# A change to a kernel

A Trainium2 kernel in raw Bass. Each change is traced through the code before it is run; then its result is given, and at the end why.

## The inputs

From the reference program:

~~~python
D_MODEL = 1024
BATCH = 1
SEQ = 512
DEPTH = 2
HEAD_DIM = 64
N_HEADS_A = D_MODEL // (2 * HEAD_DIM)
N_HEADS_B = D_MODEL // (2 * HEAD_DIM)
N_HEADS_C = D_MODEL // (2 * HEAD_DIM)
A_WIDTH = N_HEADS_A * HEAD_DIM
B_WIDTH = N_HEADS_B * HEAD_DIM
HYB_IN = 3 * A_WIDTH + 3 * B_WIDTH + N_HEADS_B
DIFF_QK = 2 * N_HEADS_C * HEAD_DIM
DIFF_V = N_HEADS_C * 2 * HEAD_DIM
D_FF = 2816
CONV_WIDTH = 3
ROPE_THETA = 10000.0
DILATED_PATTERNS = ((128, 1), (512, 4), (2048, 16))
BLOCK_Q = 128
NORM_EPS = 1e-6
SUBLN_EPS = 1e-5
N_EVEN = (DEPTH + 1) // 2
N_ODD = DEPTH // 2
D_MIX = D_MODEL
W_CONV = D_MIX // 4
W_GLA = D_MIX // 4
W_MLA = D_MIX // 4
W_CFM = D_MIX // 4
SC_WIDTH = 3
GLA_HEADS = 4
GLA_DV = W_GLA // GLA_HEADS
GLA_DK = GLA_DV // 2
GLA_LOWRANK = 16
GLA_TAU = 16.0
GLA_CHUNK = 64
MLA_HEADS = 4
MLA_V_DIM = W_MLA // MLA_HEADS
MLA_NOPE = 64
MLA_ROPE = 32
MLA_Q_RANK = 256
MLA_KV_RANK = 128
ROPE_BASE = 10000.0
Q_BLOCK = 128
CFM_WIDTH = 31
FFN_CONV_WIDTH = 3
def setup_inputs(seed=0):
    out = dict(first_inputs(seed))
    for name, value in second_inputs(seed + 1).items():
        if name != "x":
            out[name + "_2"] = value
    return out
def setup_inputs(seed=0):
    import zlib
    import numpy as np
    out = dict(_drawn_inputs(seed))
    spreads = {}
    factors = {'diff_subln': 3.844,
     'ffn_conv_b': 6.098,
     'b_gla_a_2': 8.0,
     'g_gla_head_2': 8.0,
     'g_mla_q_2': 8.0,
     'g_mla_kv_2': 7.305,
     'g_cfm_ln_2': 8.0,
     'b_cfm_ln_2': 8.0,
     'g_branch_2': 5.26}
    for name, (base, spread) in spreads.items():
        noise = np.random.default_rng([zlib.crc32(name.encode()), seed]).standard_normal(out[name].shape)
        drawn = base * np.exp(spread * noise) if base else spread * noise
        out[name] = __import__('jax').numpy.asarray(drawn.astype(out[name].dtype))
    for name, factor in factors.items():
        out[name] = (out[name] * factor).astype(out[name].dtype)
    return out
~~~

## The kernel

This version passes the check below. Parts that the changes do not touch are left out, as marked.

~~~python
import math
from contextlib import ExitStack
import concourse.bass as bass
from concourse import mybir
import numpy as np
F32 = mybir.dt.float32
F32R = mybir.dt.float32r
I32 = mybir.dt.int32
U8 = mybir.dt.uint8
ALU = mybir.AluOpType
ACT = mybir.ActivationFunctionType
P = 128
T = 512
NB = T // P
D = 1024
KD = D // P
# ... lines 17 to 19 left out
DH = 64
# ... lines 21 to 24 left out
NEG, BIG = -1e30, 3e38
# ... lines 26 to 38 left out
GROUPS = [("hyb_in", B1_IN, W8), ("out0a", KD, KH * P), ("out0b", KD, KH * P), *ffn_groups(0),
          ("diff_in", DIFF_IN, W8), ("out1a", KD, KH * P), ("out1b", KD, KH * P), *ffn_groups(1),
          ("mix_in0", MIX_IN, W8), ("out2a", KD, KH * P), ("out2b", KD, KH * P), *ffn_groups(2),
          ("mix_in1", MIX_IN, W8), ("out3a", KD, KH * P), ("out3b", KD, KH * P), *ffn_groups(3)]
FIRST = {name: sum(t for _, t, _ in GROUPS[:n]) for n, (name, _, _) in enumerate(GROUPS)}
WIDTH = [w for _, t, w in GROUPS for _ in range(t)]
# ... lines 45 to 85 left out
class Index:
    def __init__(self, n, i=None):
        self.n, self.i, self.slot = n, i, n % 2
    def at(self, k):
        return self.n + k if self.i is None else self.n + k + 2 * self.i
    def turn(self, k=0, by=1):
        v = by * (self.n // 2 + k)
        return v if self.i is None else v + by * self.i
    def after(self, k):
        return Index(self.n + k, self.i)
# ... lines 96 to 103 left out
        self.eng, self.sem, self.n, self.i, self.per = eng, sem, 0, None, 0
# ... lines 105 to 145 left out
def allocate(nc, ctx):
    b = Buffers()
    def sb(name, shape, dtype=F32):
        return ctx.enter_context(nc.sbuf_tensor(name, shape, dtype))
# ... lines 150 to 172 left out
    b.acc = sb("acc", [P, T])
# ... lines 174 to 191 left out
    b.n_lo, _ = at(low_at, "n_lo", [P, KD, T], F32R, n)
# ... lines 193 to 200 left out
    b.heads, _ = at(arena_at, "heads", [P, 16, T], F32R)
    b.qk, n = at(arena_at, "qk", [P, 16, T])
    b.v, n = at(arena_at, "v", [P, NB, D], F32, n)
# ... lines 204 to 210 left out
    b.cpad, _ = at(arena_at, "cpad", [P, 2, T + 2 * CPAD], F32, n)
    b.gate_in, _ = at(arena_at, "gate_in", [P, 4, T], F32, mx)
    b.probs2, n = at(arena_at, "probs2", [P, 6, T], F32, mx)
    b.pt2, n = at(arena_at, "pt2", [P, 2, NB, T], F32, n)
    b.scale4, _ = at(arena_at, "scale4", [P, 4, T], F32, n)
    b.decayed, _ = at(arena_at, "decayed", [P, 2, 2, T], F32, M_GG * T)
    b.G, b.X, b.S, b.O = (ctx.enter_context(nc.psum_tensor(f"bank_{x}", [P, 2, T], F32)) for x in "GXSO")
    def sem(name):
        return ctx.enter_context(nc.semaphore(name))
# ... lines 220 to 225 left out
    b.x_squared = sem("x_squared")
# ... lines 227 to 235 left out
    b.dve_order = sem("dve_order")
    b.act_order = sem("act_order")
    b.acc_ready = sem("acc_ready")
# ... lines 239 to 253 left out
    b.moment_squared = sem("moment_squared")
# ... lines 255 to 257 left out
    b.mean_taken = sem("mean_taken")
    b.normed = sem("normed")
    b.nhi_ready = sem("nhi_ready")
    b.nlo_ready = sem("nlo_ready")
# ... lines 262 to 268 left out
    b.posted = sem("posted")
    b.turned = [sem(f"turned{k}") for k in range(2)]
    b.roped = sem("roped")
    b.scored = sem("scored")
    b.masked = sem("masked")
    b.exped = sem("exped")
    b.scaled = sem("scaled")
    b.pt_ready = sem("pt_ready")
# ... lines 277 to 282 stand in the diff
    b.fox_in = sem("fox_in")
    b.fox_rows = nc.dram_tensor("fox_rows", (8, T), F32, kind="Internal").ap()
    b.lam = sem("lam")
    b.sub_sq = sem("sub_sq")
    b.sub_rs = sem("sub_rs")
    b.sub_tmp = sem("sub_tmp")
    b.angle = sem("angle")
    b.rope2 = sem("rope2")
# ... lines 291 to 334 left out
def group_tiles(name):
    return FIRST[name], next(t for n, t, _ in GROUPS if n == name)
# ... lines 337 to 349 left out
EARLY_TILES = 8
# ... lines 351 to 380 left out
def turn_halves(sp, b, a, n):
# ... lines 382 to 389 left out
    elif a.n:
        sp.wait_ge(b.sum_done, 3)
    else:
        sp.wait_ge(b.acc_ready, 1)
# ... lines 394 to 397 left out
def load_inputs(sp, b, a, names, weights):
    done = EARLY_TILES if a.n == 0 else 0
    for m in range(done, len(a.tiles) + TURN_LAG):
# ... lines 401 to 405 left out
def load_group(sp, b, name, weights, done=0):
    g0, tiles = group_tiles(name)
    width = WIDTH[g0]
    if name.startswith("out"):
        for m in range(done, tiles):
            load_tile(sp, b, Index(g0 + m), weights, m, width)
        return
    for i, g, g_next in pairs(sp, g0 + done, tiles - done):
        load_tile(sp, b, g, weights, 2 * i + done, width)
        load_tile(sp, b, g_next, weights, 2 * i + done + 1, width)
    if (tiles - done) % 2:
        load_tile(sp, b, Index(g0 + tiles - 1), weights, tiles - 1, width)
def split_lo(pool, b, g, width):
    pool.wait_ge(b.hi_ready, g.at(1))
    wait(pool, b.gemm_done, place_free(g))
    w = columns_of(g, width)
    pool.tensor_tensor(b.wlo[:, g.slot, w], b.raw[:, g.slot, w], b.whi[:, g.slot, w], ALU.subtract).then_inc(b.lo_ready, 1)
def split_lo_dve(dve, b, g):
# ... lines 424 to 429 stand in the diff
        return
    if name == "up1a":
        pool.wait_ge(b.lo_ready, g0)
# ... lines 433 to 443 stand in the diff
        done = 3
        pool.wait_ge(b.shifted, 8 * RAMPS.index(name) + 8)
        for m in range(2):
            split_lo(pool, b, Index(g0 + m), width)
        ramp_lo(pool, b, name)
    for i, g, g_next in pairs(pool, g0 + done, tiles - done):
        split_lo(pool, b, g, width)
        split_lo(pool, b, g_next, width)
    if (tiles - done) % 2:
        split_lo(pool, b, Index(g0 + tiles - 1), width)
# ... lines 454 to 456 left out
def ramp_lo(pool, b, name):
# ... lines 458 to 461 left out
    pool.wait_ge(b.nlo_ready, NORMS[n].nhi + KD)
# ... lines 463 to 475 left out
def split_hi(act, b, g, width=None):
# ... lines 477 to 479 left out
        width = WIDTH[g.n]
# ... lines 481 to 484 left out
def take(act, b, g, dst, scale=1.0, lead=True, width=None, ramp=False):
    act.wait_ge(b.gemm_done, g.at(1))
    act.activation(dst, b.G[:, g.slot, :], ACT.Copy, scale=scale).then_inc(b.evacuated, 1)
    if ramp:
        ramp_second_hi(act, b, g.after(2))
    elif lead:
        split_hi(act, b, g.after(2), width)
def take_scaled(dve, b, g, dst, scale=1.0):
    dve.wait_ge(b.gemm_done, g.at(1))
    dve.scalar_tensor_tensor(dst, b.G[:, g.slot, :], float(scale), b.rstd[:, :], ALU.mult, ALU.mult).then_inc(b.evacuated, 1)
def gemm(pe, b, g, hi, lo, pieces, ready=None, part=None, hi_at=0, lo_at=0, half=False, start=True):
# ... lines 496 to 498 left out
    out, at = b.G[:, g.slot, :], place(g.n)
    for k in part or range(pieces):
# ... lines 501 to 505 left out
        mm = pe.matmul(out, b.wlo[:, g.slot, w], hi[:, hi_at + k, :], start=False, stop=(k == pieces - 1))
    if half:
        mm.then_inc(b.half_free, 1)
    if part is None or part[-1] == pieces - 1:
        mm.then_inc(b.gemm_done, 1)
def gemm_n(pe, b, g):
    gemm(pe, b, g, b.n_hi, b.n_lo, KD)
def first_gemms_n(pe, b, g0, nlo, q=None):
    def ready(k):
        if q is not None and k == KH:
            norm_sum(pe, b, q)
        pe.wait_ge(b.nlo_ready, nlo + k + 1)
    gemm(pe, b, Index(g0), b.n_hi, b.n_lo, KD, ready)
    gemm_n(pe, b, Index(g0 + 1))
def ramp_slice_pe(pe, b, g, k, ready):
# ... lines 521 to 523 left out
    out, w = b.G[:, g.slot, :], slice(k * P, (k + 1) * P)
# ... lines 525 to 527 left out
    pe.wait_ge(b.nlo_ready, ready)
    mm = pe.matmul(out, b.whi[:, g.slot, w], b.n_lo[:, k, :], start=False, stop=(k == KD - 1))
    if k == KH - 1:
        mm.then_inc(b.half_free, 1)
    if k == KD - 1:
        mm.then_inc(b.gemm_done, 1)
def ramp_gemms_n(pe, b, name, nlo):
    g0 = FIRST[name]
# ... lines 536 to 544 left out
    gemm(pe, b, g, b.n_hi, b.n_lo, KD, None, range(KH), start=False)
# ... lines 546 to 548 left out
def norm_sum(pe, b, q):
    pe.wait_ge(b.acc_ready, q + 1)
    if q == 0:
        pe.matmul(b.S[:, 0, :], b.k["ones"], b.acc[:, :], start=True, stop=True).then_inc(b.sum_done, 1)
    else:
        pe.matmul(b.S[:, 0, :], b.k["ones"], b.acc[:, :], start=True, stop=False)
        pe.wait_ge(b.last_ready, q)
        pe.matmul(b.S[:, 0, :], b.k["ones"], b.sq[:, 0, :], start=False, stop=True).then_inc(b.sum_done, 1)
def rms_scale_act(act, b, link, q):
    exp_and_ln(act)
    act.wait_ge(b.sum_done, q + 1)
    link(act.activation(b.rstd[:, :], b.S[:, 0, :], ACT.Ln, bias=b.eps1, scale=1.0 / D))
    act.activation(b.rstd[:, :], b.rstd[:, :], ACT.Exp, scale=-0.5).then_inc(b.rstd_ready, 1)
def exp_and_ln(act):
    act.preload_act_table_set("natural_log_exp_and_others")
def gained_hi_act(act, b, gain, k):
    act.activation(b.n_hi[:, k, :], b.h[:, k, :], ACT.Copy, scale=v_(b, gain, k)).then_inc(b.nhi_ready, 1)
def gained_lo_dve(dve, b, gain, nhi, k):
    dve.wait_ge(b.nhi_ready, nhi + k + 1)
    dve.scalar_tensor_tensor(b.n_lo[:, k, :], b.h[:, k, :], v_(b, gain, k), b.n_hi[:, k, :], ALU.mult,
                             ALU.subtract).then_inc(b.nlo_ready, 1)
# ... lines 570 to 573 left out
        self.n, self.g0, self.gain, self.bias, self.nhi, self.split = n, FIRST[group], gain, bias, nhi, split
# ... lines 575 to 577 left out
        self.before = (n // 2 + n % 2) * len(WIDE_ADDS) + n // 2 * len(NARROW_ADDS)
# ... lines 579 to 593 left out
def norm_tile_pe(pe, b, x, m):
    def first(src, start=False):
        return pe.matmul(b.O[:, 0, :], b.k["ones"], src, start=start, stop=False)
    def second(src, start=False):
        return pe.matmul(b.S[:, 1, :], b.k["ones"], src, start=start, stop=False)
    if m == 2:
        pe.wait_ge(b.part_ready, x.n + 1)
        pe.matmul(b.S[:, 0, :], b.k["ones"], b.acc[:, :], start=True, stop=True).then_inc(b.part_summed, 1)
    if x.narrow and m == 6:
        pe.wait_ge(b.shift_summed, x.added("q1"))
        first(b.acc[:, :], True)
# ... lines 605 to 607 left out
    if x.plain:
        pe.wait_ge(b.plain_summed, 6)
        pe.matmul(b.O[:, 1, :], b.k["ones"], b.mixed[:, 1], start=True, stop=False)
# ... lines 611 to 620 left out
    else:
        pe.wait_ge(b.shift_summed, x.added("q6"))
        first(b.acc[:, :], True)
        second(b.mixed[:, 0], True)
    if x.plain:
        pe.wait_ge(b.plain_squared, KD)
        pe.matmul(b.O[:, 1, :], b.k["ones"], b.rstd[:, :], start=False, stop=True)
    pe.wait_ge(b.shifted, 8 * x.n + 8)
    pe.matmul(b.O[:, 0, :], b.k["ones"], b.h[:, 7, :], start=False, stop=True).then_inc(b.first_moment, 1)
# ... lines 630 to 635 left out
def norm_tile_act(act, b, x, m):
    for ahead in x.splits(m):
        split_hi(act, b, Index(x.g0 + ahead))
    if x.plain:
# ... lines 640 to 642 left out
        act.activation(b.mixed[:, 1] if m == 0 else b.rstd[:, :], b.h[:, m, :], ACT.Square).then_inc(b.plain_squared, 1)
        act.activation(b.h[:, m, :], b.h[:, m, :], ACT.Copy, scale=v_(b, "final_norm", m)).then_inc(b.gained, 1)
    if m == 2:
        act.wait_ge(b.part_summed, x.n + 1)
        act.activation(b.mean[:, :], b.S[:, 0, :], ACT.Copy, scale=1.0 / (2 * P)).then_inc(b.shift_ready, 1)
    if m == KD - 1:
        exp_and_ln(act)
    for k in x.shifts.get(m, ()):
# ... lines 651 to 654 left out
        act.activation(square_at(b, x, k), b.h[:, k, :], ACT.Square).then_inc(b.shift_squared, 1)
CENTRED = 2
def normed_bank(b, k):
    return (b.X[:, 0, :], b.X[:, 1, :], b.O[:, 1, :], b.S[:, 1, :])[k % 4]
def norm_centre_pool(pool, b, x):
    pool.wait_ge(b.mean_taken, x.n + 1)
    for k in range(CENTRED, KD):
        h = b.h[:, k, :]
        pool.wait_ge(b.shift_squared, 8 * x.n + k + 1)
        pool.tensor_tensor(h, h, b.mean[:, :], ALU.subtract).then_inc(b.centred, 1)
# ... lines 665 to 672 stand in the diff
    act.activation(b.S[:, 0, :], b.rstd[:, :], ACT.Exp, scale=-0.5).then_inc(b.scale_ready, 1)
    def biased(k):
        if x.split:
            act.wait_ge(b.nlo_ready, x.nhi + k + 1)
        act.activation(b.h[:, k, :], normed_bank(b, k), ACT.Identity, bias=v_(b, x.bias, k)).then_inc(b.h_ready, 1)
    for k in range(KD):
        act.wait_ge(b.normed, 8 * n + k + 1)
        if x.split:
# ... lines 681 to 689 left out
def norm_tile_dve(dve, b, x, m):
    n, h = x.n, [b.h[:, k, :] for k in range(KD)]
    def add(dst, one, two, name, before=None, shifted=0, squared=0):
# ... lines 693 to 701 left out
    if m == 1:
# ... lines 703 to 705 left out
        dve.tensor_tensor(b.acc[:, :], h[0], h[1], ALU.add).then_inc(b.part_ready, 1)
# ... lines 707 to 717 left out
    acc, total = b.acc[:, :], b.mixed[:, 0]
    if x.narrow and m == 4:
        add(acc, h[2], h[3], "d3", shifted=4)
# ... lines 721 to 726 left out
    if not x.narrow and m == 3:
        add(acc, h[2], h[3], "d3", shifted=4)
# ... lines 729 to 732 left out
    if not x.narrow and m == 5:
        add(acc, acc, h[4], "d4", "d3", shifted=5)
        add(total, total, square_at(b, x, 4), "q4", "q3", squared=5)
    if not x.narrow and m == 6:
        add(acc, acc, h[5], "d5", "d4", shifted=6)
        add(acc, acc, h[6], "d6", "d5", shifted=7)
        add(total, total, square_at(b, x, 5), "q5", "q4", squared=6)
        add(total, total, square_at(b, x, 6), "q6", "q5", squared=7)
def norm_end_dve(dve, b, x):
    n, h = x.n, [b.h[:, k, :] for k in range(KD)]
    def low(k):
        dve.wait_ge(b.nhi_ready, x.nhi + k + 1)
        dve.scalar_tensor_tensor(b.n_lo[:, k, :], normed_bank(b, k), v_(b, x.bias, k), b.n_hi[:, k, :], ALU.add,
                                 ALU.subtract).then_inc(b.nlo_ready, 1)
    dve.wait_ge(b.first_moment, n + 1)
    if x.plain:
        dve.tensor_scalar(b.mixed[:, 1], b.O[:, 1, :], EPS2 / D, EPS1 * EPS2, ALU.mult, ALU.add).then_inc(b.plain_summed, 1)
    dve.wait_ge(b.moment_squared, n + 1)
    dve.wait_ge(b.second_moment, n + 1)
    variance = dve.scalar_tensor_tensor(b.rstd[:, :], b.S[:, 1, :], 1.0 / D, b.acc[:, :], ALU.mult, ALU.subtract)
    if x.plain:
        variance.then_inc(b.plain_summed, 1)
# ... lines 755 to 760 stand in the diff
    dve.wait_ge(b.scale_ready, 2 * n + 2)
    for k in range(KD):
        if k < CENTRED:
            dve.wait_ge(b.dve_centred, CENTRED * n + k + 1)
        else:
            dve.wait_ge(b.centred, (KD - CENTRED) * n + k - CENTRED + 1)
        if k >= 4:
# ... lines 768 to 775 left out
    g0, tiles = group_tiles(name)
# ... lines 777 to 782 left out
    g0, tiles = group_tiles(name)
    width = WIDTH[g0]
# ... lines 785 to 798 left out
def products_dve(dve, b, name, alpha):
    g0, tiles = group_tiles(name)
    for i, g, g_next in pairs(dve, g0, tiles):
        for s, x in enumerate((g, g_next)):
            h = b.h[:, bass.ds(2 * i + s, 1), :].rearrange("p a t -> p (a t)")
            dve.wait_ge(b.gemm_done, x.at(1))
            dve.scalar_tensor_tensor(h, h, float(alpha), b.G[:, x.slot, :], ALU.mult, ALU.add).then_inc(b.evacuated, 1)
def squared_products_dve(dve, b, link, name, gain, nhi):
    g0, tiles = group_tiles(name)
    link(dve.memset(b.acc[:, :], 0.0))
    for k in range(tiles):
        if k == tiles - 1:
            dve.sem_inc(b.acc_ready, 1)
# ... lines 812 to 815 left out
        if k == tiles - 1:
            dve.sem_inc(b.last_ready, 1)
        else:
            link(dve.tensor_tensor(b.acc[:, :], b.acc[:, :], b.sq[:, 0, :], ALU.add))
# ... lines 820 to 822 left out
def ffn_up_pe(pe, b, name, nlo, q):
    g0, tiles = group_tiles(name)
    done = 2
    if name in RAMPS:
# ... lines 827 to 829 left out
        done = 4
    else:
        first_gemms_n(pe, b, g0, nlo, q)
    for i, g, g_next in pairs(pe, g0 + done, tiles - done):
# ... lines 834 to 836 left out
    g0, tiles = group_tiles(name)
    scaled = c0 < 2 * FC
    def chunk(g, g_next, c, j, width, width_next, ramp=False, gated=False):
# ... lines 840 to 870 left out
    g0, tiles = group_tiles(name)
# ... lines 872 to 921 left out
def ffn_dve(dve, b, link, f, gain=None, nhi=0, norm=None):
# ... lines 923 to 926 left out
    for half, tag in enumerate("ab"):
# ... lines 928 to 934 left out
        elif half == 0:
            products_dve(dve, b, f"down{f}{tag}", 1.0 if first_block else ALPHA)
        elif norm:
# ... lines 938 to 942 left out
def transpose_pe(pe, b, g, p, src):
    pe.wait_ge(b.evacuated, g.at(1))
    wait(pe, b.x_free[p.slot], p.turn())
    for j in range(NB):
        mm = pe.transpose(b.X[:, p.slot, j * P:(j + 1) * P], src[:, j * P:(j + 1) * P], b.k["ident"])
    mm.then_inc(b.posted, 1)
# ... lines 949 to 955 left out
    dve.tensor_copy(dst, b.X[:, p.slot, :].rearrange("p (j c) -> p j c", j=NB)).then_inc(b.x_free[p.slot], 1)
def rope_dve(dve, b, link, a, r, x, cos, sin):
    s = r % 2
    dve.wait_ge(b.turned[s], 64 * ((a.rope0 + r) // 2 + 1))
    link.mark(dve.tensor_tensor(x, x, cos, ALU.mult))
    link(dve.tensor_tensor(b.sq[:, s, :], b.sq[:, s, :], sin, ALU.mult))
    dve.tensor_tensor(x, x, b.sq[:, s, :], ALU.add).then_inc(b.roped, 1)
def at1(x, n):
# ... lines 964 to 975 stand in the diff
def hyb_in_act(act, b):
    for n in range(1, ATT_HYB.lead):
        split_hi(act, b, Index(ATT_HYB.g0 + n + 2))
def diff_in_act(act, b):
    for n in range(ATT_DIFF.lead):
        split_hi(act, b, Index(ATT_DIFF.g0 + n + 2))
def hyb_in_dve(dve, b, link):
# ... lines 983 to 994 left out
def forget_log_act(act, b, link):
    act.wait_ge(b.fox, 3)
    link(act.activation(forget(b, 3), forget(b, 2), ACT.Exp, scale=-1.0))
# ... lines 998 to 1013 left out
def input_take_dve(dve, b, a, n):
# ... lines 1015 to 1018 left out
    elif kind == "f":
# ... lines 1020 to 1040 left out
def inputs_pe(pe, b, a, step):
    for n, part in a.parts.get(step, ()):
        input_gemm_pe(pe, b, a, n, part)
    for n in follows(a, step):
        input_follow_pe(pe, b, a, n)
# ... lines 1046 to 1069 left out
        step = at // slices
# ... lines 1071 to 1086 left out
def count_posts(a, post, order):
    order = [x for x in order if x[0] != "in" or a.tiles[x[1]][0] == "v"]
    assert len(set(order)) == len(order) and all(kind != "v" for kind, _ in a.tiles[:a.lead - 1])
    a.in_posts = {n: post + order.index(("in", n)) for n, (kind, _) in enumerate(a.tiles) if kind == "v"}
    return order
class Attention:
    def __init__(self, n, heads, branches, causal, per_out, post):
# ... lines 1094 to 1099 left out
        self.steps = self.units + self.lag + 3
# ... lines 1101 to 1131 left out
def attention_pe(pe, b, a, taken, also=lambda step: None):
    for step in range(a.steps):
        u, w, t = step, step - a.lag - 1, step - a.lag
        if u < a.units:
            h, i = a.unit(u)
            for branch in range(a.branches):
                wait(pe, b.masked, max(a.read(u - 3 + a.branches, branch), a.masked0))
                products = a.scores(b, h, i, branch)
                for n, (q, k) in enumerate(products):
                    mm = pe.matmul(a.bank(b, u, branch)[:, 0:a.keys(i)], q, k, start=(n == 0), stop=(n == len(products) - 1))
            mm.then_inc(b.scored, 1)
        if 0 <= w < a.units and w % a.group == a.group - 1:
# ... lines 1144 to 1147 left out
            for j in range(NB):
                first = j * P if a.causal else 0
                for h in heads:
                    mm = pe.matmul(b.O[a.rows(h), (a.out0 + out) % 2, first:T], a.values(b, h, j), a.pt(b, h)[:, j, first:T],
                                   start=(j == 0), stop=(j == NB - 1), skip_group_check=True)
                    if j == NB - 1:
                        mm.then_inc(b.headed, 1)
        if 0 <= t < a.units:
# ... lines 1156 to 1159 left out
            for j in range(a.keys(i) // P):
                mm = pe.transpose(b.X[:, p.slot, j * P:(j + 1) * P], a.probs(b, t)[:, j * P:(j + 1) * P], b.k["ident"])
            mm.then_inc(b.posted, 1)
        also(step)
def attention_act(act, b, a, on_out, also=lambda step: None):
    for step in range(a.steps):
        u, t, w = step, step - a.lag, step - a.lag - 2
        if u < a.units:
            h, i = a.unit(u)
            for branch in range(a.branches):
                act.wait_ge(b.masked, a.read(u, branch))
                x, s = a.probs(b, u, branch)[:, 0:a.keys(i)], a.small(u, branch)
                ins = act.activation(x, x, ACT.Exp, bias=b.nmax[:, s:s + 1], scale=-1.0, accum_out=b.den[:, s:s + 1])
# ... lines 1173 to 1186 left out
def attention_dve(dve, b, a, link, on_out, also=lambda step: None):
    for step in range(a.steps):
# ... lines 1189 to 1196 left out
        for branch in range(a.branches):
            if u < a.units:
# ... lines 1199 to 1204 left out
                dve.tensor_tensor_reduce(out=a.probs(b, u, branch)[:, 0:n], in0=a.bank(b, u, branch)[:, 0:n],
                                         in1=a.mask(b, h, i)[:, 0:n], scale=-1.0, scalar=BIG, op0=ALU.add,
# ... lines 1207 to 1225 left out
DVE_SPLITS = FIRST["diff_in"] + 14
OUT_HYB = Halves(0, (0, KH, 2 * KH, 3 * KH))
OUT_DIFF = Halves(1, (0, KD, KH, KD + KH))
class HybridPairs:
    def __init__(self, post):
        self.n, self.pairs, self.lag, self.buffers, self.group = 0, 8, LAG[0], 3, NB
        self.units = self.pairs * NB
        self.steps = self.units + self.lag + 3
        self.g0 = FIRST["hyb_in"]
        plan_inputs(self, HYB_TILES, 4, 6, 4)
        order = []
        for step in range(self.steps):
# ... lines 1238 to 1258 left out
class DifferentialHeads:
    def __init__(self, post):
        self.n, self.heads, self.lag, self.buffers, self.group = 1, 8, LAG[1], 3, NB
        self.units = self.heads * NB
        self.steps = self.units + self.lag + 3
        self.unit0, self.scaled0, self.masked0, self.head0 = UNITS0[1], SCALED0[1], 64, HEADS0[1]
        self.g0 = FIRST["diff_in"]
        plan_inputs(self, DIFF_TILES, 4, 6, 8)
        order = []
        for step in range(self.steps):
# ... lines 1269 to 1293 left out
def hyb_scores_pe(pe, b, a, u):
# ... lines 1295 to 1298 left out
    for x in range(2):
        q, k = b.qk[a.rows(x), a.tile(o), i * P:(i + 1) * P], b.qk[a.rows(x), a.tile(o) + 4, 0:a.keys(i)]
        mm = pe.matmul(b.S[:, x, 0:a.keys(i)], q, k, start=True, stop=True)
    mm.then_inc(b.scored, 1)
def hyb_values_pe(pe, b, a, o):
# ... lines 1304 to 1306 left out
    if o >= 2:
        pe.wait_ge(b.nlo_ready, 8 + o - 1)
    for j in range(NB):
        for x in range(2):
            h = 2 * o + x
            mm = pe.matmul(b.O[a.rows(x), o % 2, j * P:T], b.v[:, j, h * DH:(h + 1) * DH], b.pt[:, x, j, j * P:T],
                           start=(j == 0), stop=(j == NB - 1), skip_group_check=True)
            if j == NB - 1:
                mm.then_inc(b.headed, 1)
def hyb_transposes_pe(pe, b, a, t):
    o, i = a.unit(t)
    for x in range(2):
# ... lines 1319 to 1321 left out
        for j in range(i + 1):
            mm = pe.transpose(b.X[:, p.slot, j * P:(j + 1) * P], b.probs[:, a.small(t, x), j * P:(j + 1) * P], b.k["ident"])
        mm.then_inc(b.posted, 1)
def hyb_attention_pe(pe, b):
    a = ATT_HYB
    for step in range(a.steps):
        u, w, t = step, step - a.lag - 1, step - a.lag
        if u < a.units:
            hyb_scores_pe(pe, b, a, u)
        if 0 <= w < a.units and w % NB == NB - 1:
# ... lines 1332 to 1342 stand in the diff
         None, x.at[0], x.at[1])
def out_part_pe(pe, b, x, m, part):
    gemm(pe, b, Index(x.b + m), b.heads, b.heads, KH,
         (lambda k: pe.wait_ge(b.nlo_ready, x.nlo + KH + k + 1)) if m == 0 else None, part, x.at[2], x.at[3])
def out_second_pe(pe, b, x):
    for m in range(2):
        out_part_pe(pe, b, x, m, range(KH - 1, KH))
    for m in range(2, KD):
        gemm(pe, b, Index(x.b + m), b.heads, b.heads, KH, None, None, x.at[2], x.at[3])
def hyb_attention_act(act, b, link):
    a, outa = ATT_HYB, FIRST["out0a"]
    for step in range(a.steps):
        u, t, w = step, step - a.lag, step - a.lag - 2
        if u < a.units:
            o, i = a.unit(u)
            for x in range(2):
# ... lines 1359 to 1361 left out
                ins = act.activation(y, y, ACT.Exp, bias=b.nmax[:, n:n + 1], scale=-1.0, accum_out=b.den[:, n:n + 1])
# ... lines 1363 to 1373 left out
        if w >= 0 and w % NB == NB - 1:
            o = w // NB
            act.wait_ge(b.headed, 2 * o + 2)
            act.activation(b.heads[:, a.tile(o), :], b.O[:, o % 2, :], ACT.Copy).then_inc(b.nhi_ready, 1)
# ... lines 1378 to 1391 left out
def out_second_act(act, b, x):
    for m in range(KD):
# ... lines 1394 to 1397 left out
        act.activation(b.sq[:, (m + 1) % 2, :], b.h[:, m, :], ACT.Square).then_inc(b.resid_squared, 1)
def hyb_attention_dve(dve, b, link):
    a, outa = ATT_HYB, FIRST["out0a"]
    for step in range(a.steps):
# ... lines 1402 to 1408 left out
        for x in range(2):
            if u < a.units:
# ... lines 1411 to 1418 left out
                dve.tensor_tensor_reduce(out=b.probs[:, n, 0:keys], in0=b.S[:, x, 0:keys], in1=a.mask(b, o, i, x)[:, 0:keys],
                                         scale=-1.0, scalar=BIG, op0=ALU.add, op1=ALU.min,
# ... lines 1421 to 1426 left out
        if w >= 0 and w % NB == NB - 1:
            o = w // NB
            dve.wait_ge(b.nhi_ready, 8 + o + 1)
            dve.tensor_tensor(b.heads[:, a.tile(o) + 4, :], b.O[:, o % 2, :], b.heads[:, a.tile(o), :],
                              ALU.subtract).then_inc(b.nlo_ready, 1)
# ... lines 1432 to 1445 left out
def residual_dve(dve, b, g, m):
    dve.wait_ge(b.gemm_done, g.n + 1)
    h = b.h[:, m, :]
    dve.tensor_tensor(h, h, b.G[:, g.slot, :], ALU.add).then_inc(b.evacuated, 1)
def out_second_dve(dve, b, link, x):
    link(dve.memset(b.acc[:, :], 0.0))
    for m in range(KD):
# ... lines 1453 to 1456 left out
        if m:
# ... lines 1458 to 1460 left out
            dve.tensor_tensor(b.acc[:, :], b.acc[:, :], b.sq[:, m % 2, :], ALU.add).then_inc(b.resid_summed, 1)
    dve.wait_ge(b.resid_summed, x.sums + KD - 1)
    dve.sem_inc(b.acc_ready, 1)
    gained_lo_dve(dve, b, x.gain, x.gained, KD - 1)
    dve.wait_ge(b.resid_squared, x.squares + KD)
    dve.sem_inc(b.last_ready, 1)
# ... lines 1467 to 1483 left out
def diff_scores_pe(pe, b, a, u):
# ... lines 1485 to 1489 left out
    for x in range(2):
        rows = slice(DH * x, DH * x + DH)
        mm = pe.matmul(b.S[:, x, 0:a.keys(i)], b.qk[rows, h, i * P:(i + 1) * P], b.qk[rows, KD + h, 0:a.keys(i)],
                       start=True, stop=True)
    mm.then_inc(b.scored, 1)
def diff_values_pe(pe, b, a, h):
# ... lines 1496 to 1498 left out
    for j in range(NB):
        mm = pe.matmul(b.O[:, h % 2, j * P:T], b.v[:, j, h * P:(h + 1) * P], b.pt[:, h % 2, j, j * P:T], start=(j == 0),
                       stop=(j == NB - 1), skip_group_check=True)
    mm.then_inc(b.headed, 1)
def diff_transposes_pe(pe, b, a, t):
# ... lines 1504 to 1507 left out
    for j in range(i + 1):
        mm = pe.transpose(b.X[:, p.slot, j * P:(j + 1) * P], b.probs[:, a.small(t, 0), j * P:(j + 1) * P], b.k["ident"])
    mm.then_inc(b.posted, 1)
# ... lines 1511 to 1515 left out
def diff_attention_pe(pe, b):
    a = ATT_DIFF
    for step in range(a.steps):
# ... lines 1519 to 1525 left out
        inputs_pe(pe, b, a, step)
# ... lines 1527 to 1529 left out
        if step == a.steps - 3:
# ... lines 1531 to 1533 left out
        if step == a.steps - 2:
            out_part_pe(pe, b, OUT_DIFF, 1, range(KH - 1))
def diff_attention_act(act, b, link):
    a = ATT_DIFF
    for step in range(a.steps):
        u, t = step, step - a.lag
        if u < a.units:
            h, i = a.unit(u)
            for x in range(2):
# ... lines 1543 to 1545 left out
                ins = act.activation(y, y, ACT.Exp, bias=b.nmax[:, n:n + 1], scale=-1.0, accum_out=b.den[:, n:n + 1])
# ... lines 1547 to 1558 left out
        if a.normed(step) is not None:
            h = a.normed(step)
            act.wait_ge(b.headed, a.head0 + h + 1)
            act.activation(b.mixed[:, h % 2, :], b.O[:, h % 2, :], ACT.Square).then_inc(b.sub_sq, 1)
# ... lines 1563 to 1568 left out
def head_root_act(act, b, link, a, h):
# ... lines 1570 to 1572 left out
    act.activation(b.mean[:, :], b.X[:, p.slot, :], ACT.Ln, bias=b.eps2, scale=1.0 / P).then_inc(b.x_free[p.slot], 1)
    taken_out(act, b, p)
    act.activation(b.mean[:, :], b.mean[:, :], ACT.Exp, scale=-0.5).then_inc(b.sub_rs, 1)
# ... lines 1576 to 1578 left out
def head_scale_dve(dve, b, h):
    dve.wait_ge(b.sub_rs, h + 1)
    if h >= 2:
        dve.wait_ge(b.nlo_ready, OUT_DIFF.nlo + h - 1)
    dve.scalar_tensor_tensor(b.ntmp[:, h % 2, :], b.O[:, h % 2, :], v_(b, "subln"), b.mean[:, :], ALU.mult,
                             ALU.mult).then_inc(b.sub_tmp, 1)
def head_lo_dve(dve, b, h):
    dve.wait_ge(b.nhi_ready, OUT_DIFF.nlo + h + 1)
    dve.tensor_tensor(b.heads[:, KD + h, :], b.ntmp[:, h % 2, :], b.heads[:, h, :], ALU.subtract).then_inc(b.nlo_ready, 1)
def diff_attention_dve(dve, b, link):
    a = ATT_DIFF
    for step in range(a.steps):
# ... lines 1591 to 1667 left out
SCAN_ACT = sum(u[3] == "act" for u in SCAN)
SCAN_DVE = len(SCAN) - SCAN_ACT
# ... lines 1670 to 1681 left out
def scan_scores_pe(pe, b, l, which, part=None):
# ... lines 1683 to 1691 left out
    for first in range(uses[0], uses[-1] + 1, 4):
        part = SCAN[first][2]
        for n in range(first, first + 4):
            if n >= 4:
                who = SCAN[n - 4][3]
                done = l * (SCAN_ACT if who == "act" else SCAN_DVE) + scan_count(n - 3, who)
                pe.wait_ge(b.g_copy_act if who == "act" else b.g_copy_dve, done)
        for j in range(2 if which == FAR[1] else NB):
            for n in range(first, first + 4):
# ... lines 1701 to 1706 left out
                mm = pe.matmul(out[:, j * width:(j + 1) * width], k[rows, s * P:(s + 1) * P], q[rows, t:t + width],
                               start=True, stop=True)
                if j == (1 if which == FAR[1] else NB - 1):
                    mm.then_inc(b.g_score, 1)
def scan_copy_act(act, b, l, which, only=None):
# ... lines 1712 to 1735 left out
def scan_decays_dve(dve, b, link, l, turn):
# ... lines 1737 to 1748 left out
    dve.sem_inc(b.g_diff, 1)
def scan_exp_act(act, b, l, turn):
    act.wait_ge(b.g_diff, l * len(LEVELS) + turn + 1)
    x = decayed(b, turn)
    act.activation(x, x, ACT.Exp, scale=1.0 / GLA_TAU).then_inc(b.g_exp, 1)
def scan_mask_dve(dve, b, l, level):
    for n, (lev, h, _, _) in enumerate(SCAN):
# ... lines 1756 to 1772 left out
def ones_pe(pe, b, p, ones, tiles):
    free_bank(pe, b, p)
    for n, x in enumerate(tiles):
        mm = pe.matmul(b.X[:, p.slot, :], b.k[ones], x, start=(n == 0), stop=(n == len(tiles) - 1))
    mm.then_inc(b.posted, 1)
# ... lines 1778 to 1781 left out
MLA_SCALE = (MLA_NOPE + MLA_ROPE) ** -0.5
# ... lines 1783 to 1789 left out
def mixer_pe(pe, b, l):
    g0 = FIRST[f"mix_in{l}"]
# ... lines 1792 to 1836 left out
    for j in range(NB):
        mm = pe.matmul(latent_values(b)[:, j // 2, j % 2], b.mx[:, M_CKV, j * P:(j + 1) * P], b.ukv[:, 2 * P:],
                       start=True, stop=True)
        if j % 2:
            mm.then_inc(b.latent_v, 1)
    for m in UQ_ORDER:
        p = x_at(l, "UQ", m)
        free_bank(pe, b, p)
        for k in range(2):
            mm = pe.matmul(b.X[:, p.slot, :], b.uq[:, k, m * P:(m + 1) * P], b.mx[:, M_CQ + k, :], start=(k == 0),
                           stop=(k == 1))
        mm.then_inc(b.posted, 1)
# ... lines 1849 to 1852 left out
    for pair in range(2):
        for j in range(NB):
            for h in (2 * pair, 2 * pair + 1):
                rows, at = slice(DH * (h % 2), DH * (h % 2) + DH), (h * NB + j) * T
                mm = pe.matmul(b.O[rows, pair, :], b.mx[:, M_GV + pair, j * P + DH * (h % 2):j * P + DH * (h % 2) + DH],
                               b.scores_t[:, at:at + T], start=(j == 0), stop=(j == NB - 1), skip_group_check=True)
                if j == NB - 1:
                    mm.then_inc(b.g_pv, 1)
# ... lines 1861 to 1899 left out
def mix_out_pe(pe, b, l, half, m, part):
    at = KH * (half == "b")
    gemm(pe, b, Index(FIRST[f"out{2 + l}{half}"] + m), b.n_hi, b.n_lo, KH,
         (lambda k: pe.wait_ge(b.nlo_ready, 56 + 24 * l + at + k + 1)) if m == 0 else None, part, at, at)
# ... lines 1904 to 1907 left out
    g0 = FIRST[f"mix_in{l}"]
# ... lines 1909 to 1920 left out
def mixer_act(act, b, link, l, mixw):
    g0 = FIRST[f"mix_in{l}"]
# ... lines 1923 to 1942 left out
    link(act.activation(x, x, ACT.Exp, scale=-1.0))
# ... lines 1944 to 1956 left out
    for turn, level in enumerate(LEVELS):
# ... lines 1958 to 1965 left out
        if turn == 6:
            act.wait_ge(b.evacuated, g0 + M_CQ + 2)
            for src, dst in ((M_CKV, b.sq[:, 0, :]), (M_CQ, b.sq[:, 1, :]), (M_CQ + 1, b.mixed[:, 0, :])):
                act.activation(dst, b.mx[:, src, :], ACT.Square).then_inc(b.mla_sq, 1)
# ... lines 1970 to 1972 left out
    for d, (dst, n) in enumerate(((b.rstd, P), (b.mean, 2 * P))):
        p = x_at(l, "SUMS", d)
        act.wait_ge(b.posted, p.at(1))
        act.activation(dst[:, :], b.X[:, p.slot, :], ACT.Ln, bias=b.eps2, scale=1.0 / n).then_inc(b.x_free[p.slot], 1)
    for d, dst in enumerate((b.rstd, b.mean)):
        taken_out(act, b, x_at(l, "SUMS", d))
        act.activation(dst[:, :], dst[:, :], ACT.Exp, scale=-0.5).then_inc(b.mla_rs, 1)
# ... lines 1980 to 1985 left out
    for m in UQ_ORDER:
        p = x_at(l, "UQ", m)
        act.wait_ge(b.posted, p.at(1))
        if m < 2:
            act.activation(b.mla_q[0:MLA_NOPE, 2 * m, :], b.X[0:MLA_NOPE, p.slot, :], ACT.Copy, scale=MLA_SCALE)
            act.activation(b.mla_q[0:MLA_NOPE, 2 * m + 1, :], b.X[MLA_NOPE:, p.slot, :], ACT.Copy,
                           scale=MLA_SCALE).then_inc(b.x_free[p.slot], 1)
        else:
            act.activation(b.mx[:, M_CKV, :], b.X[:, p.slot, :], ACT.Copy, scale=MLA_SCALE).then_inc(b.x_free[p.slot], 1)
# ... lines 1995 to 1999 left out
    for j in range(2):
        act.wait_ge(b.g_out, 2 * l + j + 1)
        act.activation(b.mixed[:, j, :], b.mx[:, M_GK + j, :], ACT.Square).then_inc(b.head_sq, 1)
    def also(step):
        if step == LATE_STEPS - 1:
            tile(LATE_TILES)
        if step == 2:
            for j, dst in enumerate((b.rstd, b.mean)):
                p = x_at(l, "HEAD", j)
                act.wait_ge(b.posted, p.at(1))
                act.activation(dst[:, :], b.X[:, p.slot, :], ACT.Ln, bias=b.eps2, scale=1.0 / DH).then_inc(b.x_free[p.slot], 1)
        if step == 3:
            p = x_at(l, "MEAN")
            act.wait_ge(b.posted, p.at(1))
            act.activation(b.acc[:, :], b.X[:, p.slot, :], ACT.Copy, scale=1.0 / (2 * P)).then_inc(b.x_free[p.slot], 1)
            for j, dst in enumerate((b.rstd, b.mean)):
                taken_out(act, b, x_at(l, "HEAD", j))
                act.activation(dst[:, :], dst[:, :], ACT.Exp, scale=-0.5).then_inc(b.head_rs, 1)
        if step == 5:
            act.wait_ge(b.cfm_c, l + 1)
            for j in range(2):
                act.activation(b.mixed[:, j, :], b.mx[:, M_A + j, :], ACT.Square).then_inc(b.cfm_sq, 1)
        if step == 9:
            p = x_at(l, "VAR")
            act.wait_ge(b.posted, p.at(1))
            act.activation(b.acc[:, :], b.X[:, p.slot, :], ACT.Ln, bias=b.eps2, scale=1.0 / (2 * P)).then_inc(b.x_free[p.slot], 1)
        if step == 10:
            taken_out(act, b, x_at(l, "VAR"))
            act.activation(b.acc[:, :], b.acc[:, :], ACT.Exp, scale=-0.5).then_inc(b.cfm_rs, 1)
        if step == 14:
# ... lines 2030 to 2033 left out
            exp_and_ln(act)
# ... lines 2035 to 2043 left out
        if step == ATT_MLA[l].steps - 2:
            branch_squares_act(act, b, l, 3)
        if step == ATT_MLA[l].steps - 1:
# ... lines 2047 to 2056 left out
def branch_squares_act(act, b, l, n):
    number, tile = BRANCHES[n]
    done, count = {0: (b.y_a, l + 1), 1: (b.y_b, 2 * (l + 1)), 3: (b.y_d, 2 * (l + 1)), 2: (b.out_taken, 2 + 2 * l)}[number]
    act.wait_ge(done, count)
    if n:
        act.wait_ge(b.posted, x_at(l, f"BRANCH{n - 1}").at(1))
    for j in range(2):
        act.activation(b.sq[:, j, :], b.mx[:, tile + j, :], ACT.Square).then_inc(b.br_sq, 1)
def branch_take_act(act, b, l, n):
    p = x_at(l, f"BRANCH{n}")
    act.wait_ge(b.posted, p.at(1))
    act.activation(b.scale4[:, n, :], b.X[:, p.slot, :], ACT.Ln, bias=b.eps2, scale=1.0 / (2 * P)).then_inc(b.x_free[p.slot], 1)
def branch_act(act, b, l, n):
    taken_out(act, b, x_at(l, f"BRANCH{n}"))
    act.activation(b.scale4[:, n, :], b.scale4[:, n, :], ACT.Exp, scale=-0.5).then_inc(b.br_rs, 1)
# ... lines 2072 to 2077 left out
def branch_scale_dve(dve, b, l, n):
# ... lines 2079 to 2082 left out
    if n >= 2:
        dve.wait_ge(b.nlo_ready, 56 + 24 * l + 2 * n - 2)
# ... lines 2085 to 2087 left out
def branch_lo_dve(dve, b, l, n):
    for j in range(2):
        k = 2 * n + j
        dve.wait_ge(b.nhi_ready, 56 + 24 * l + k + 1)
        dve.tensor_tensor(b.n_lo[:, k, :], branch_tmp(b, n, j), b.n_hi[:, k, :], ALU.subtract).then_inc(b.nlo_ready, 1)
def mix_residual_dve(dve, b, g, m, alpha):
    dve.wait_ge(b.gemm_done, g.n + 1)
    h = b.h[:, m, :]
    dve.scalar_tensor_tensor(h, h, float(alpha), b.G[:, g.slot, :], ALU.mult, ALU.add).then_inc(b.evacuated, 1)
# ... lines 2097 to 2111 left out
def mixer_dve(dve, b, link, l):
    g0 = FIRST[f"mix_in{l}"]
# ... lines 2114 to 2120 left out
    dve.sem_inc(b.gate_abs, 1)
# ... lines 2122 to 2128 left out
    dve.sem_inc(b.decay_ready, 1)
    for turn in range(4):
        scan_decays_dve(dve, b, link, l, turn)
    def taps(turn):
        first = sum(TAPS[:turn])
        with dve.Fori(0, TAPS[turn]) as i:
            for j in range(2):
                dve.wait_ge(b.conv_tap[j], l * CFM_W + 1 + first + i)
                dve.scalar_tensor_tensor(b.O[:, j, :], b.cpad[:, j, bass.ds(i + (first + 1), T)],
                                         v_(b, f"cfm_dw{l}", 2 * i + (2 * first + 2 + j)), b.O[:, j, :], ALU.mult,
                                         ALU.add).then_inc(b.conv_tap[j], 1)
    def last_tap():
        k = CFM_W - 1
        assert sum(TAPS) == k - 1
        for j in range(2):
            dve.wait_ge(b.conv_tap[j], l * CFM_W + k)
            dve.scalar_tensor_tensor(b.mx[:, M_A + j, :], b.cpad[:, j, k:k + T], v_(b, f"cfm_dw{l}", 2 * k + j),
                                     b.O[:, j, :], ALU.mult, ALU.add).then_inc(b.conv_tap[j], 1)
# ... lines 2147 to 2150 left out
    for j in range(2):
        dve.tensor_scalar(b.O[:, j, :], b.cpad[:, j, 0:T], v_(b, f"cfm_dw{l}", j), None,
# ... lines 2153 to 2176 left out
    dve.sem_inc(b.cfm_u, 1)
# ... lines 2178 to 2184 left out
    for j in range(2):
        dve.wait_ge(b.g_pv, 4 * l + 2 * j + 2)
        dve.tensor_copy(b.mx[:, M_GK + j, :], b.O[:, j, :]).then_inc(b.g_out, 1)
# ... lines 2188 to 2193 left out
    def also(step):
# ... lines 2195 to 2198 left out
        if step in (1, 2, 3):
            for j in range(2):
                short_conv(j, step - 1)
        if step == 4:
# ... lines 2203 to 2205 left out
            dve.sem_inc(b.y_a, 1)
            taken_out(dve, b, x_at(l, "MEAN"))
            for j in range(2):
                link(dve.tensor_tensor(b.mx[:, M_A + j, :], b.mx[:, M_A + j, :], b.acc[:, :], ALU.subtract))
            dve.sem_inc(b.cfm_c, 1)
# ... lines 2211 to 2220 left out
        if step == 11:
            for j in range(2):
                dve.wait_ge(b.cfm_rs, l + 1)
                x = b.mx[:, M_A + j, :]
                dve.scalar_tensor_tensor(x, x, v_(b, f"cfm_g{l}", j), b.acc[:, :], ALU.mult, ALU.mult).then_inc(b.cfm_n, 1)
        for n, (scale, low) in enumerate(((8, 10), (10, 12), (18, 20))):
            if step == scale:
# ... lines 2228 to 2233 left out
    def on_out(pair):
        dve.wait_ge(b.headed, HEADS0[2 + l] + 2 * pair + 2)
        dve.tensor_copy(b.mx[:, M_GV + pair, :], b.O[:, pair, :]).then_inc(b.out_taken, 1)
    attention_dve(dve, b, ATT_MLA[l], link, on_out, also)
    branch_scale_dve(dve, b, l, 3)
    branch_lo_dve(dve, b, l, 3)
def start_dve(dve, b, link):
    def weights_lo(g):
        dve.wait_ge(b.hi_ready, g.n + 1)
        dve.tensor_tensor(b.wlo[:, g.slot, 0:W8], b.raw[:, g.slot, 0:W8], b.whi[:, g.slot, 0:W8],
                          ALU.subtract).then_inc(b.lo_ready, 1)
# ... lines 2245 to 2250 stand in the diff
        gained_lo_dve(dve, b, "attn_norm0", 0, k)
# ... lines 2252 to 2257 stand in the diff
    dve.sem_inc(b.acc_ready, 1)
# ... lines 2259 to 2264 stand in the diff
        gained_hi_act(act, b, "attn_norm0", k)
        if k == 1:
            split_hi(act, b, Index(0))
    split_hi(act, b, Index(1))
    for k in range(KD):
        act.activation(square_buffer(b, k), b.h[:, k, :], ACT.Square).then_inc(b.x_squared, 1)
    split_hi(act, b, Index(2))
def program(nc, x, const, vec, glmask, lam, mixw, pos, weights, out):
    with ExitStack() as ctx:
# ... lines 2274 to 2276 left out
        def _(sp):
            load_start(sp, b, weights["hyb_in"], x, const, vec, lam, glmask, pos)
            for name, _, _ in GROUPS:
# ... lines 2280 to 2289 left out
        def _(pool):
            for name, _, _ in GROUPS:
# ... lines 2292 to 2297 left out
        def _(pe):
# ... lines 2299 to 2311 left out
        def _(act):
# ... lines 2313 to 2332 left out
        def _(dve):
# ... lines 2334 to 2367 left out
    rot, width = np.zeros((P, P)), MLA_ROPE
# ... lines 2369 to 2390 left out
def ffn_arrays(n, up, down):
    gate_up = up.reshape(D, 2, FC, P).transpose(0, 2, 1, 3).reshape(D, 2 * FF)
# ... lines 2393 to 2425 left out
    width = 512
# ... lines 2427 to 2429 left out
def arrays_of(x):
    w, v = x["hyb_w_in"][0], {}
    v["hyb_in"] = weight_tiles(columns(w, *[part for tile in HYB_TILES for part in hybrid_columns(*tile)]))
    v["diff_in"] = weight_tiles(columns(x["diff_w_qkv"][0], *[("qkv".index(kind) * D + P * o, P) for kind, o in DIFF_TILES]))
# ... lines 2434 to 2436 left out
    for l in range(LAYERS):
# ... lines 2438 to 2442 left out
        rows = [x["w_out_2"][l][2 * P * n:2 * P * (n + 1)] for n, _ in BRANCHES]
# ... lines 2444 to 2450 left out
    return {"x": np.ascontiguousarray(x["x"][0].T).reshape(KD, P, T), "const": constant_columns(), "vec": small_vectors(x),
            "glmask": level_masks(), "lam": np.ascontiguousarray(x["diff_lambda"][0].T), "mixw": np.stack(small),
            "pos": x["positions_2"].reshape(1, T), **{f"w_{n}": v[n] for n, _, _ in GROUPS}}
def kernel(**inputs):
# ... lines 2455 to 2461 left out
    program(nc, aps["x"], aps["const"], aps["vec"], aps["glmask"], aps["lam"], aps["mixw"], aps["pos"],
            {n: aps[f"w_{n}"] for n, _, _ in GROUPS}, out)
    r = run_bass_kernel_spmd(nc, [arrays], core_ids=[0])
    return np.ascontiguousarray(r.results[0]["out"].reshape(D, T).T).reshape(1, T, D)
~~~

## The check

Each version is built for the chip and then run in the instruction-level simulator with its race detector on. The run must end, and the outputs must be finite and agree with the reference within bounds. A version can fail by a data race, a semaphore race, a deadlock, NaN or inf, wrong values, a read of memory that it has not written, or a refusal by the build. The simulator fills memory that was never written with NaN and refuses most reads of bytes that still belong to an earlier tile. The race detector takes semaphore waits and drains, with what follows from them, as order. Queue order serves between TensorE's matmuls and transposes, except in the row-tile case below; on another engine it does not order a compute instruction's write after an earlier compute instruction's read, whatever the distance. It also counts as data races, when nothing orders them, two engines on one PSUM bank and 32-partition quadrant, reads included; two matmuls from different row tiles of one tiling mode into one bank and quadrant; and two Pool instructions in which different Q7 cores both read or both write the same 16 partitions, the cores being counted from each operand's start partition. A wait on an engine's compute instruction covers its earlier compute instructions. Most reads of SBUF or PSUM bytes last written under another tensor's name are refused, padding included.

## Change 1, to the kernel above

~~~diff
--- before.py
+++ after.py
@@ -277,6 +277,8 @@
     b.headed = sem("headed")
     b.out_taken = sem("out_taken")
     b.fox = sem("fox")
+    b.zeroed = sem("zeroed")
+    b.zeros_read = sem("zeros_read")
     b.dve_centred = sem("dve_centred")
     b.fox_masked = sem("fox_masked")
     b.fox_out = sem("fox_out")
@@ -424,6 +426,7 @@
     w = columns_of(g, WIDTH[g.n])
     dve.wait_ge(b.hi_ready, g.n + 1)
     dve.tensor_tensor(b.wlo[:, g.slot, w], b.raw[:, g.slot, w], b.whi[:, g.slot, w], ALU.subtract).then_inc(b.lo_ready, 1)
+FOLLOWED = {"up0a": 16 + KD, "diff_in": 24 + KD, "up1a": 40 + KD}
 def split_lo_group(pool, b, name):
     g0, tiles = group_tiles(name)
     if name.startswith("out1"):
@@ -433,11 +436,16 @@
     width, done = WIDTH[g0], 0
     if g0 == 0:
         pool.wait_ge(b.lo_ready, 2)
+        pool.wait_ge(b.acc_ready, 1)
         done = 2
     if name.startswith("out"):
         for m in range(tiles):
             split_lo(pool, b, Index(g0 + m), width)
         return
+    if name in FOLLOWED:
+        split_lo(pool, b, Index(g0), width)
+        pool.wait_ge(b.nlo_ready, FOLLOWED[name])
+        done = 1
     if name == "diff_in":
         tiles = DVE_SPLITS - g0
     if name in RAMPS:
@@ -665,8 +673,8 @@
 def norm_end_act(act, b, x):
     n = x.n
     act.wait_ge(b.first_moment, n + 1)
+    act.activation(b.acc[:, :], b.O[:, 0, :], ACT.Square, scale=1.0 / D).then_inc(b.moment_squared, 1)
     act.activation(b.mean[:, :], b.O[:, 0, :], ACT.Copy, scale=1.0 / D).then_inc(b.mean_taken, 1)
-    act.activation(b.acc[:, :], b.O[:, 0, :], ACT.Square, scale=1.0 / D).then_inc(b.moment_squared, 1)
     act.wait_ge(b.variance_ready, n + 1)
     act.activation(b.rstd[:, :], b.rstd[:, :], ACT.Ln, bias=b.zero if x.plain else b.eps2).then_inc(b.scale_ready, 1)
     act.wait_ge(b.scale_ready, 2 * n + 1)
@@ -755,6 +763,7 @@
         dve.wait_ge(b.plain_summed, 8)
         variance = dve.tensor_tensor(b.rstd[:, :], b.rstd[:, :], b.mixed[:, 1], ALU.add)
     variance.then_inc(b.variance_ready, 1)
+    dve.wait_ge(b.mean_taken, n + 1)
     for k in range(CENTRED):
         dve.wait_ge(b.shift_squared, 8 * n + k + 1)
         dve.scalar_tensor_tensor(h[k], b.O[:, 0, :], -1.0 / D, h[k], ALU.mult, ALU.add).then_inc(b.dve_centred, 1)
@@ -964,12 +973,17 @@
     return x[:, n, :] if isinstance(n, int) else x[:, bass.ds(n, 1), :].rearrange("p a t -> p (a t)")
 def hyb_in_pe(pe, b):
     a = ATT_HYB
+    pe.wait_ge(b.zeroed, 1)
+    for _ in range(START_FILL):
+        pe.matmul(b.G[:, 1, :], b.acc[:, 0:P], b.acc[:, :], start=True, stop=True)
+    pe.nop().then_inc(b.zeros_read, 1)
     gemm(pe, b, Index(a.g0), b.n_hi, b.n_lo, KD, lambda k: pe.wait_ge(b.nlo_ready, k + 1))
     gemm(pe, b, Index(a.g0 + 1), b.n_hi, b.n_lo, KD, None, range(KD // 2))
     pe.wait_ge(b.square_in, 16)
     norm_sum(pe, b, 0)
     gemm(pe, b, Index(a.g0 + 1), b.n_hi, b.n_lo, KD, None, range(KD // 2, KD))
     inputs_start_pe(pe, b, a)
+START_FILL = 8
 def diff_in_pe(pe, b):
     first_gemms_n(pe, b, ATT_DIFF.g0, 24, 2)
     inputs_start_pe(pe, b, ATT_DIFF)
@@ -1332,11 +1346,14 @@
             hyb_values_pe(pe, b, a, w // NB)
         if 0 <= t < a.units:
             hyb_transposes_pe(pe, b, a, t)
-        inputs_pe(pe, b, a, step)
         m = step - a.out_step
+        if m != 1:
+            inputs_pe(pe, b, a, step)
         if 0 <= m < KD:
             out_first_pe(pe, b, OUT_HYB, m)
-        elif step >= a.steps - 2:
+        if m == 1:
+            inputs_pe(pe, b, a, step)
+        if step >= a.steps - 2:
             out_part_pe(pe, b, OUT_HYB, step - a.steps + 2, range(KH - 1))
 def out_first_pe(pe, b, x, m):
     gemm(pe, b, Index(x.a + m), b.heads, b.heads, KH, (lambda k: pe.wait_ge(b.nlo_ready, x.nlo + k + 1)) if m == 0 else None,
@@ -2245,6 +2262,7 @@
     for n, value in enumerate((1.0, EPS1, EPS2, 0.0)):
         link(dve.memset(b.small[:, n:n + 1], value))
     link(dve.memset(b.acc[:, :], 0.0))
+    dve.sem_inc(b.zeroed, 1)
     dve.wait_ge(b.gains_in, 16)
     for k in range(KD):
         dve.wait_ge(b.x_in[k * X_LOADS // KD], 16)
@@ -2252,6 +2270,7 @@
         if k == 1:
             weights_lo(Index(0))
     weights_lo(Index(1))
+    dve.wait_ge(b.zeros_read, 1)
     for k in range(KD):
         dve.wait_ge(b.x_squared, k + 1)
         link(dve.tensor_tensor(b.acc[:, :], b.acc[:, :], square_buffer(b, k), ALU.add))
@@ -2259,6 +2278,7 @@
 def square_buffer(b, k):
     return (b.mixed, b.sq, b.ntmp, b.vst)[k // 2][:, k % 2]
 def start_act(act, b):
+    exp_and_ln(act)
     act.wait_ge(b.gains_in, 16)
     for k in range(KD):
         act.wait_ge(b.x_in[k * X_LOADS // KD], 16)
~~~

### Trace

1. Hunks in order.
   - Two semaphores, `zeroed` and `zeros_read`.
   - A table `FOLLOWED` (24, 32, 48).
   - `split_lo_group`: Pool waits `acc_ready` 1 in group 0; for three groups it splits tile 0, waits `nlo_ready`, and sets `done = 1`.
   - `norm_end_act`: the Square of `b.O[:, 0, :]` into `acc` now precedes the Copy into `mean`.
   - `norm_end_dve`: a wait on `mean_taken`.
   - `hyb_in_pe`: a wait on `zeroed`, eight matmuls from `acc` into `b.G[:, 1, :]`, then a `nop` that increments `zeros_read`; `START_FILL = 8`.
   - `hyb_attention_pe`: `inputs_pe` moves behind `out_first_pe` at m = 1, and `elif` becomes `if`.
   - `start_dve`: increments `zeroed`, waits `zeros_read` before the sums into `acc`.
   - `start_act`: a table preload.

2. `FOLLOWED` counts. `first_gemms_n(pe, b, ATT_DIFF.g0, 24, 2)` puts diff_in at 24..32. The hybrid heads use `8 + o - 1`, hence 8..16, and up0a takes 16..24. With the differential heads at 32..40, up1a takes 40..48, and the mixer's 56 leaves 48..56 for mix_in0. The constants 24, 32 and 48 are the ends of each norm.

3. Can Pool's wait for 24 in up0a hold back what produces 24? The `nlo_ready` increments come from `gained_lo_dve`, which waits for `nhi_ready` from ACT and follows the out0b residuals. Those need out0b's low weights, which Pool split in the previous group. Only the low half of tile g0+1 and later is delayed. `gemm` g0 uses tile g0, split before the wait, and g0+1 follows all eight slices of g0 on PE. The raw slot of g0+1 stays occupied, which delays the load of g0+3; that tile's place also needs later gemms. No cycle appears in the printed lines.

4. Trips with `done = 1`. For diff_in `tiles = 14`, so `tiles - done = 13`: six pairs cover g0+1..g0+12, and the odd tail splits `Index(g0 + 13)`. Every tile is split once. The slot is `n % 2` of the starting index.

5. Pool's `acc_ready` 1 in group 0. `acc_ready` comes from DVE after eight `x_squared` values. ACT issues those squares before `split_hi(act, b, Index(2))`, and Pool's first tile is 2. None of DVE's eight sums waits on Pool. The new wait costs no progress, provided `zeros_read` arrives.

6. `norm_end_act` order. `variance` reads `acc`, and `dve.wait_ge(b.moment_squared, n + 1)` still covers that write. Formerly that wait also covered the Copy from `b.O[:, 0, :]`; now the Copy may still be running. DVE's PSUM reads ahead of the centring are `b.S[:, 1, :]` and, when plain, `b.O[:, 1, :]`, both other banks, because each [P, 2, T] fp32 tensor holds one 2 KiB bank per index. Its next read of O bank 0 is `scalar_tensor_tensor(h[k], b.O[:, 0, :], ...)`, and `dve.wait_ge(b.mean_taken, n + 1)` precedes it. Pool's centring also waits `mean_taken`. The new DVE line closes the bank question.

7. `hyb_attention_pe`. Could `if` run `out_part_pe` on a step where the `elif` did not? `out_second_pe` finishes m = 0 and 1 with only slice KH-1, so the passing version must already have run both partial steps in the last two steps, outside 0 <= m < 8. The two forms are equal. At m = 1 the inputs work now follows out gemm 1. An input gemm there would already have come after out gemm 0 in the old order, which the running indices forbid; what can remain is a follow-up transpose. Its source wait is `evacuated`, and `out_first_pe` posts nothing, so the order of posts stands. The follow tables are left out, so nothing further is claimed.

8. The filler's operands. `lhsT = b.acc[:, 0:P]` is [128, 128] fp32 and `rhs` is [128, 512] fp32, output 512 fp32 columns in one bank; all legal. The bytes are the memset zeros: `link(dve.memset(b.acc[:, :], 0.0))`, then `dve.sem_inc(b.zeroed, 1)`. The body of `link` is partly left out, but its use before a dependent `sem_inc` in `squared_products_dve` is the same pattern of waiting for the write. G bank 1 is next written by PE itself with gemm g0+1, which starts its own group. No other engine needs that bank before `gemm_done` 2.

9. When does `zeros_read` rise? The lines are:
   `pe.matmul(b.G[:, 1, :], b.acc[:, 0:P], b.acc[:, :], start=True, stop=True)` eight times, with no increment on any, then `pe.nop().then_inc(b.zeros_read, 1)`.
   The Trainium skill's page "PSUM — Partial Sum Buffer" gives this very sequence and calls it unsafe. A nop runs on the sequencer, which waits only until earlier instructions are dispatched, so the increment can fire while a matmul is in flight. Its rule is to put the increment on the producing matmul or on a drain. Here `zeros_read` = 1 therefore says only that the eight matmuls were handed over.

10. What does that wait guard? DVE executes `dve.wait_ge(b.zeros_read, 1)`, then for k = 0 `dve.wait_ge(b.x_squared, 1)` and `tensor_tensor(b.acc, b.acc, square_buffer(b, 0), ALU.add)`, a write over [128, 512] of `acc`. The eighth filler still reads both `acc[:, 0:P]` and `acc[:, :]`.

11. Is there another path from the fillers' end to that write? `x_squared` comes from ACT, which waits on loads and on nothing of PE here. `weights_lo(Index(0))` and `weights_lo(Index(1))` wait `hi_ready` 1 and 2. `gained_lo_dve` waits `nhi_ready`. The first completion signal from PE is `gemm_done` on gemm 0, and no printed DVE line waits for it before the sums. PE's read of `acc` and DVE's write of `acc` rest on the nop alone. The stale product is discarded, so values would not show it; the order itself is missing.

12. Deadlock at the start: PE waits `zeroed`, set before any DVE wait on loads in the printed part; DVE waits `zeros_read` only after both weight splits. The chain is acyclic. `START_FILL` is a module name read at call time. The ACT preload at the start only selects a table set.

13. Weighing. The counts, norm reorder and PE reorder close. The one open place is the write-after-read on `acc` between the filler matmuls and DVE's first sum, guarded by a nop's increment. A data race is forecast. The remaining doubt is whether the detector takes a nop on PE's queue as an instruction whose wait covers the matmuls before it; then the version would pass.

Verdict before the run: it fails with a data race (chance of passing: 40 in 100).

### Result

The version failed with a data race.

~~~text
RaceCondition: Single-core race (core 0)
WRITE(acc) without proper synchronization with prior op READ(acc) which is PE instruction #8, but this WRITE is only synchronized with PE instructions through #0.
Prior Instruction I-1816 :  PE Matmult out=[dt.float32@bank_G_set+512:[[1024, 128], [1, 512]]] in=[dt.float32@acc_set:[[512, 128], [1, 512]], dt.float32@acc_set:[[512, 128], [1, 128]]] start_tensor_calc=True stop_tensor_calc=True tile_size=(128, 128) tile_position=(0, 0) 
Current Instruction I-12783 : DVE TensorTensor wait:S[x_squared]>=1 out=[dt.float32@acc_set:[[512, 128], [1, 512]]] in=[dt.float32@acc_set:[[512, 128], [1, 512]], dt.float32@mixed_set:[[1024, 128], [1, 512]]] op=AluOpType.add  update:S[dve_order]++1
~~~

## Trying a fix

Steps 9 to 11 found this fault. The READ(acc) by PE instruction #8 is the eighth filler matmul; the DVE TensorTensor waiting x_squared >= 1 is the first sum, synchronized with PE only through #0. The increment of zeros_read must move from the nop to that last matmul.

~~~diff
--- before.py
+++ after.py
@@ -976,6 +976,6 @@
     pe.wait_ge(b.zeroed, 1)
     for _ in range(START_FILL):
-        pe.matmul(b.G[:, 1, :], b.acc[:, 0:P], b.acc[:, :], start=True, stop=True)
-    pe.nop().then_inc(b.zeros_read, 1)
+        mm = pe.matmul(b.G[:, 1, :], b.acc[:, 0:P], b.acc[:, :], start=True, stop=True)
+    mm.then_inc(b.zeros_read, 1)
     gemm(pe, b, Index(a.g0), b.n_hi, b.n_lo, KD, lambda k: pe.wait_ge(b.nlo_ready, k + 1))
     gemm(pe, b, Index(a.g0 + 1), b.n_hi, b.n_lo, KD, None, range(KD // 2))
~~~

The increment now fires when the eighth matmul completes, and matmuls complete in program order, so the wait on zeros_read covers all eight reads of acc before DVE's first sum. The count stays 1 and no new wait is added, so no deadlock arises. What remains is a second fault hidden by this one, such as in the moved inputs of the hybrid attention, the norm reorder or Pool's waits, whose left-out lines cannot be checked. Chance of passing: 85 in 100.

The patched version passed the check.

The run confirms that moving the increment to the eighth filler closes the race on `acc`; it was not run on a chip. This cures the fault and keeps the whole change. DVE's first sum can no longer overlap the last filler, which is the order required. No other trailing `nop` is printed. The `FOLLOWED` waits, norm reorder and PE reorder passed together; no run tested any of them alone.

## Why change 1 failed

The deciding rule is on the Trainium skill's page "PSUM — Partial Sum Buffer": an increment attached to an engine instruction fires on completion, while one on a `nop` can fire with earlier matmuls still in flight. Before the change no filler read `acc`; the first printed PE read is in `norm_sum`, behind `acc_ready`, after the sums.

On a chip the missing order is real by that page. Its only victim is a filler's operand, though: the product in `b.G[:, 1, :]` is discarded, and DVE's write to `acc` is unharmed by a late read. Likely no output changes; not run.

The trace in hindsight. Steps 9 to 11 decided it, and they hold. The message settles the doubt in step 13, "whether the detector takes a nop on PE's queue as an instruction whose wait covers the matmuls before it": it does not.

The patched version keeps the `FOLLOWED` waits, the norm reorder and the PE reorder, so the check raised nothing against steps 2 to 7. Step 7 leaned on left-out follow tables, step 8 on the partly unseen body of `link`, and step 4 traced only `diff_in`.

To carry over. When another engine must wait until matmuls have finished with a buffer, whether they read it or write it, check that the increment it waits for is on the last of those matmuls, on a later matmul or on a drain, or stands behind a wait or drain that covers them. A nop behind them, with no wait or drain between that covers them, does not signal their completion.
